# A change to a kernel

A Trainium2 kernel in raw Bass for eight cores. Each change is traced through the code before it is run; then its result is given, and at the end why.

## The inputs

From the reference program:

~~~python
D_MODEL = 1024
BATCH = 16
SEQ = 2048
DEPTH = 2
CHUNK = 64
N_MIXERS = 2
N_A = (DEPTH + 1) // 2
N_B = DEPTH // 2
CONV_W = 3
CONV_GROUPS = 16
HG_EXPAND = 128
HG_HEADS = D_MODEL // HG_EXPAND
HG_DV = D_MODEL // HG_HEADS
MEM_LEN = 256
X_HEADS = 4
X_HEAD_DIM = D_MODEL // X_HEADS
D_FF = ((8 * D_MODEL // 3 + 255) // 256) * 256
EPS = 1e-6
kernel_name = "hybrid_shortconv_hgrn2_memxattn"
def setup_inputs(seed: int = 0) -> dict:
    key = jax.random.key(seed)
    ks = jax.random.split(key, 24)
    d = D_MODEL
    def w(k, shape, fan_in):
        return jax.random.normal(k, shape, jnp.float32) * fan_in ** -0.5
    def gain(k, shape):
        return 1.0 + 0.02 * jax.random.normal(k, shape, jnp.float32)
    return {
        "x": jax.random.normal(ks[0], (BATCH, SEQ, d), jnp.float32),
        "mem": jax.random.normal(ks[1], (BATCH, MEM_LEN, d), jnp.float32),
        "norm_mix": gain(ks[2], (DEPTH, d)),
        "conv_w_in": w(ks[3], (N_A, d, 3 * d), d),
        "conv_w": w(ks[4], (N_A, CONV_W, d), CONV_W),
        "conv_w_out": w(ks[5], (N_A, d, d), d),
        "hgrn_w_in": w(ks[6], (N_B, d, 4 * d), d),
        "hgrn_w_out": w(ks[7], (N_B, d, d), d),
        "hgrn_norm": gain(ks[8], (N_B, d)),
        "hgrn_lb": 0.5 * jax.random.normal(ks[9], (DEPTH, d), jnp.float32),
        "norm_xattn": gain(ks[10], (DEPTH, d)),
        "norm_mem": gain(ks[11], (DEPTH, d)),
        "xattn_w_q": w(ks[12], (DEPTH, d, d), d),
        "xattn_w_kv": w(ks[13], (DEPTH, d, 2 * d), d),
        "xattn_w_o": w(ks[14], (DEPTH, d, d), d),
        "norm_ffn": gain(ks[15], (DEPTH, d)),
        "ffn_w_in": w(ks[16], (DEPTH, d, 2 * D_FF), d),
        "ffn_w_out": w(ks[17], (DEPTH, D_FF, d), D_FF),
        "final_norm": gain(ks[18], (d,)),
    }
~~~

## The kernel

This version passes the check below. Parts that the changes do not touch are left out, as marked.

~~~python
import numpy as np
from contextlib import ExitStack
import concourse.bass as bass
import concourse.mybir as mybir
from concourse.bass_utils import run_bass_kernel_spmd
F32 = mybir.dt.float32
BF16 = mybir.dt.bfloat16
ALU = mybir.AluOpType
AF = mybir.ActivationFunctionType
D = 1024
DFF = 2816
MEM = 256
EPS = 1e-6
NSLOT = 4
EPOCH = 4096
ENGINES = ("pe", "act", "dve", "pool", "sp")
class Op:
    __slots__ = ("eng", "fn", "reads", "writes", "dma", "idx", "waits", "signal", "count", "semkey")
# ... lines 19 to 21 left out
        self.reads = tuple(reads)
        self.writes = tuple(writes)
        self.dma = dma
# ... lines 25 to 28 left out
class Prog:
    def __init__(self):
        self.ops = []
    def add(self, eng, fn, reads=(), writes=(), dma=None):
# ... lines 33 to 36 left out
    def pe(self, fn, reads=(), writes=()):
        return self.add("pe", fn, reads, writes)
    def act(self, fn, reads=(), writes=()):
        return self.add("act", fn, reads, writes)
    def dve(self, fn, reads=(), writes=()):
        return self.add("dve", fn, reads, writes)
    def pool(self, fn, reads=(), writes=()):
        return self.add("pool", fn, reads, writes)
    def dma(self, q, stream, fn, reads=(), writes=()):
        return self.add(q, fn, reads, writes, dma=stream)
    def analyze(self, force_signal=()):
# ... lines 48 to 101 left out
        self.semkeys = list(cnt.keys())
# ... lines 103 to 119 left out
    def emit(self, sems, block, final_waits=()):
        per = {e: [o for o in self.ops if o.eng == e] for e in ENGINES}
        def run(name):
            def body(eng):
                for op in per[name]:
# ... lines 125 to 127 left out
                    if op.signal:
                        ins.then_inc(sems[op.semkey], 16 if op.dma is not None else 1)
                if name == "sp":
# ... lines 131 to 137 left out
        block.sync(run("sp"))
FFN_GROUPS = ((0, 8), (8, 8), (16, 6))
def layer_pieces(l):
    out = []
    if l % 2 == 0:
        j = l // 2
        for m in range(8):
            blocks = [("conv_w_in", j, 0, 8, sec * 1024 + m * 128, 128, sec * 128) for sec in range(3)]
            out.append(("conv_in", m, blocks))
        for p in range(2):
            out.append(("out", ("conv", p, 8), [("conv_w_out", j, 0, 8, p * 512, 512, 0)]))
    else:
        j = l // 2
        for p in range(4):
            for (s0, s1) in ((0, 1), (2, 3)):
                out.append(("gla", (p, s0), [("hgrn_w_in", j, 0, 8, s0 * 1024 + p * 256, 256, 0),
# ... lines 154 to 165 stand in the diff
            blocks = [("ffn_w_in", l, 0, 8, fa * 128, 128, 0),
                      ("ffn_w_in", l, 0, 8, fb * 128, 128, 128),
                      ("ffn_w_in", l, 0, 8, DFF + fa * 128, 128, 256),
                      ("ffn_w_in", l, 0, 8, DFF + fb * 128, 128, 384)]
            out.append(("ffn_in", 2 * q, blocks))
        for p in range(2):
            out.append(("out", ("ffn", p, nf), [("ffn_w_out", l, f0 * 128, nf, p * 512, 512, 0)]))
    return out
def all_pieces():
    res = []
    for l in range(2):
        res.append(layer_pieces(l))
    return res
def pack_weights(inputs):
    pcs = all_pieces()
    n = sum(len(p) for p in pcs)
    wp = np.zeros((n, 128, 8, 512), np.float32)
    j = 0
# ... lines 184 to 190 stand in the diff
    return wp.reshape(n, 128, 8 * 512)
def _fm(v):
    return np.asarray(v, np.float32).reshape(8, 128).T
CST_COLS = {}
def pack_consts(inputs):
    cols = []
    off = [0]
    def put(name, arr):
        CST_COLS[name] = (off[0], arr.shape[1])
        off[0] += arr.shape[1]
        cols.append(arr)
    for l in range(2):
        put("g_mix%d" % l, _fm(inputs["norm_mix"][l]))
        put("g_xa%d" % l, _fm(inputs["norm_xattn"][l]))
        put("g_mem%d" % l, _fm(inputs["norm_mem"][l]))
        put("g_ffn%d" % l, _fm(inputs["norm_ffn"][l]))
    put("g_fin", _fm(inputs["final_norm"]))
    put("gn", _fm(inputs["hgrn_norm"][0]))
    for jj in range(3):
        put("cw%d" % jj, _fm(inputs["conv_w"][0][jj]))
    for jj in range(2):
        put("lb%d" % jj, _fm(inputs["hgrn_lb"][jj]))
    return np.ascontiguousarray(np.concatenate(cols, axis=1))
def const_tables():
# ... lines 215 to 217 left out
    return np.ascontiguousarray(np.concatenate([ident, tri], axis=1))
def build_program(S, NSEQ, nsub=6, final=True):
    NT = S // 512
# ... lines 221 to 228 left out
    xd = nc.dram_tensor("xT", [NSEQ, D, S], F32, kind="ExternalInput").ap()
    md = nc.dram_tensor("memT", [NSEQ, D, MEM], F32, kind="ExternalInput").ap()
# ... lines 231 to 234 left out
    P = Prog()
    es = ExitStack()
    sb = lambda name, shape, dt: es.enter_context(nc.sbuf_tensor(name, shape, dt))
    xT = sb("xT_sb", [128, 8, S], F32)
    hT = sb("hT_sb", [128, 8, S], BF16)
    aT = sb("aT_sb", [128, 8, S], BF16)
    slots = [sb("slot%d" % i, [128, 8, 512], BF16) for i in range(NSLOT)]
    NF, NB = 11, 12
    big = sb("F_sb", [128, NF, 512], F32)
    Fp = [big[:, i, :] for i in range(NF)]
    car = sb("car", [128, 8, 2], F32)
    zcol = sb("zcol", [128, 1], F32)
    bsm = sb("B_sb", [128, NB, 512], BF16)
    Bp = [bsm[:, i, :] for i in range(NB)]
    cst = sb("cst_sb", [128, ncst], F32)
    ctab = big[:, 10, 0:256]
    identb = sb("identb", [128, 128], BF16)
    onesb = sb("onesb", [128, 128], BF16)
    maskb = sb("maskb", [128, 128], BF16)
    half = sb("half", [128, 8], F32)
    nhalf = sb("nhalf", [128, 8], F32)
    hbias = sb("hbias", [128, 8], F32)
    gqk = sb("gqk_sb", [128, 4, 1032], BF16)
    gq = [gqk[:, i, 0:1024].rearrange("p (h t) -> p h t", h=2) for i in range(2)]
    gk = [gqk[:, 2 + i, 0:1024].rearrange("p (h t) -> p h t", h=2) for i in range(2)]
    vcar = [gqk[:, i, 0:1028].bitcast(F32) for i in range(2)]
    gv = [bsm[:, 2 + 2 * i:4 + 2 * i, :] for i in range(2)]
    gkt = bsm[:, 6:8, :].rearrange("p a (b t) -> p (a b) t", b=4)
    gat = [Bp[8 + i].rearrange("p (j t) -> p j t", j=4) for i in range(2)]
    gT = sb("gT", [128, 256], F32)
    gU = sb("gU", [128, 256], F32)
    gTb = sb("gTb", [128, 4, 256], BF16)
# ... lines 267 to 272 stand in the diff
    def nps():
        r = ps_state["ring"]
        b = r[ps_state["n"] % len(r)]
        ps_state["n"] += 1
        return b
    def cc(name, c=None):
        o, n = CST_COLS[name]
        if c is None:
            return cst[:, o:o + n]
        return cst[:, o + c:o + c + 1]
    P.dma("sp", "cst0", lambda e: e.dma_start(out=cst[:], in_=cstd), writes=["cst"])
    P.dma("sp", "cst1", lambda e: e.dma_start(out=ctab, in_=ctabd), writes=[("F", 10)])
    P.dve(lambda e: e.tensor_copy(out=identb[:], in_=ctab[:, 0:128]), reads=[("F", 10)], writes=["identb"])
    P.dve(lambda e: e.tensor_copy(out=maskb[:], in_=ctab[:, 128:256]), reads=[("F", 10)], writes=["maskb"])
    P.dve(lambda e: e.memset(onesb[:], 1.0), writes=["onesb"])
    P.dve(lambda e: e.tensor_tensor(out=half[:], in0=cc("lb0"), in1=cc("lb1"), op=ALU.subtract),
          reads=["cst"], writes=["half"])
    P.act(lambda e: e.activation(out=half[:], in_=half[:], func=AF.Sigmoid), reads=["half"], writes=["half"])
    P.dve(lambda e: e.tensor_scalar(out=nhalf[:], in0=half[:], scalar1=-0.5, scalar2=None, op0=ALU.mult),
          reads=["half"], writes=["nhalf"])
    P.dve(lambda e: e.tensor_scalar(out=half[:], in0=half[:], scalar1=0.5, scalar2=None, op0=ALU.mult),
          reads=["half"], writes=["half"])
    P.dve(lambda e: e.tensor_scalar(out=hbias[:], in0=nhalf[:], scalar1=1.0, scalar2=None, op0=ALU.add),
          reads=["nhalf"], writes=["hbias"])
    P.dve(lambda e: e.memset(zcol[:], 0.0), writes=["zcol"])
    def xtok(c, tt):
        return ("x", c, tt)
    def htok(tt):
        return ("h", tt)
    def atok(c, tt):
        return ("a", c, tt)
    def norm_squares(src_fn, N, reads, btmps, cs):
        for c in cs:
            bi = btmps[c % len(btmps)]
            P.act(lambda e, c=c, bi=bi: e.activation(out=Bp[bi][:, 0:N], in_=src_fn(c), func=AF.Square),
                  reads=[reads(c)], writes=[("B", bi)])
    def norm_sums(pb, N, btmps, cs):
        for c in cs:
            bi = btmps[c % len(btmps)]
# ... lines 312 to 327 stand in the diff
        for c0 in range(0, 8, n):
            cs = range(c0, min(8, c0 + n))
            norm_squares(src_fn, N, reads, btmps, cs)
            norm_sums(pb, N, btmps, cs)
        norm_scale(src_fn, g_name, N, reads, out_fn, out_writes, ftmp, pb)
    pending = []
    def flush():
        while pending:
            pending.pop(0)()
    def norm_late(src_fn, g_name, N, reads, out_fn, out_writes, ftmp, after=None):
        btmps = list(range(8))
        norm_squares(src_fn, N, reads, btmps, range(8))
        def rest():
            pb = nps()
            norm_sums(pb, N, btmps, range(8))
            norm_scale(src_fn, g_name, N, reads, out_fn, out_writes, ftmp, pb)
            if after is not None:
                after()
        pending.append(rest)
    def out_stage(slot, stok, info, after_tile=None):
        _, p, nkc = info
        for tt in range(NT):
            ts = slice(tt * 512, (tt + 1) * 512)
            for mo in range(4):
                pb = nps()
                ca = p * 4 + mo
                for kc in range(nkc):
                    P.pe(lambda e, kc=kc, mo=mo, pb=pb, ts=ts: e.matmul(
                        psb[pb][:], lhsT=slot[:, kc, mo * 128:(mo + 1) * 128], rhs=aT[:, kc, ts],
                        start=(kc == 0), stop=(kc == nkc - 1)),
                        reads=[stok, atok(kc, tt)], writes=[("ps", pb)])
                P.dve(lambda e, ca=ca, pb=pb, ts=ts: e.tensor_tensor(out=xT[:, ca, ts], in0=psb[pb][:],
                                                                     in1=xT[:, ca, ts], op=ALU.add),
# ... lines 361 to 371 stand in the diff
        def hook(tt):
            if tt >= 1:
                norm_one(g_name, tt - 1)
            if tt == NT - 1:
                norm_one(g_name, tt, late)
        return hook
    vstate = {"n": 0}
    def conv_in(slot, stok, m, tts):
        for tt in tts:
            ts = slice(tt * 512, (tt + 1) * 512)
            k = vstate["n"] % 2
            vstate["n"] += 1
            vb, vtk = vcar[k], ("gq", k)
            if tt == 0:
# ... lines 386 to 389 left out
            for sec in range(3):
                pb = nps()
                pbs.append(pb)
                for kc in range(8):
                    P.pe(lambda e, kc=kc, sec=sec, pb=pb, ts=ts: e.matmul(
                        psb[pb][:], lhsT=slot[:, kc, sec * 128:(sec + 1) * 128], rhs=hT[:, kc, ts],
                        start=(kc == 0), stop=(kc == 7)),
                        reads=[stok, htok(tt)], writes=[("ps", pb)])
            pgb, pgc, pu = pbs
            fu, fz = 2 + (tt % 2), 4 + (tt % 2)
            P.act(lambda e, pu=pu, fu=fu: e.activation(out=Fp[fu], in_=psb[pu][:], func=AF.Copy),
                  reads=[("ps", pu)], writes=[("F", fu)])
# ... lines 402 to 407 left out
            P.act(lambda e, vb=vb, fz=fz, m=m: e.activation(out=Fp[fz], in_=vb[:, 2:514], func=AF.Copy,
                                                            scale=cc("cw2", m)),
# ... lines 410 to 421 left out
    def conv_stage(take, free, after):
        held = [take() for _ in range(4)]
        k = 0
        for tts in ((0, 1), (2,), (3,)):
            for m in range(4):
                for tt in tts:
                    conv_in(*held[m], m, (tt,))
# ... lines 429 to 431 left out
                if tts == (3,):
                    free()
        for m in range(4, 8):
            conv_in(*take(), m, range(NT))
            free()
    def ffn_in(slot, stok, lc0):
        for tt in range(NT):
            if tt == 1:
                flush()
            ts = slice(tt * 512, (tt + 1) * 512)
            for l2 in range(2):
                pa, pbk = nps(), nps()
                for (pb, co) in ((pa, l2 * 128), (pbk, 256 + l2 * 128)):
                    for kc in range(8):
                        P.pe(lambda e, kc=kc, pb=pb, co=co, ts=ts: e.matmul(
                            psb[pb][:], lhsT=slot[:, kc, co:co + 128], rhs=hT[:, kc, ts],
                            start=(kc == 0), stop=(kc == 7)),
                            reads=[stok, htok(tt)], writes=[("ps", pb)])
                fs = 6 + ((2 * tt + l2) % 2)
                lc = lc0 + l2
                P.act(lambda e, pa=pa, fs=fs: e.activation(out=Fp[fs], in_=psb[pa][:], func=AF.Silu),
                      reads=[("ps", pa)], writes=[("F", fs)])
# ... lines 454 to 552 stand in the diff
            P.dve(lambda e, i=i: e.memset(gat[i], 0.0), writes=[("B", 8 + i)])
        XF = bsm[:, 10:12, :].rearrange("p a b -> p (a b)").bitcast(F32)
        TH = ((0, 1), (2, 3))
        LB, EM = (4, 5), (6, 7)
        SQ = ((8, 9), (10, 11))
        units = [(p, tt) for p in range(4) for tt in range(NT)]
        wts = {}
        small = {"n": 0}
        def F(i):
            return XF if i == 11 else big[:, i, :]
        def ft(*ix):
            out = []
            for i in ix:
                out.extend([("B", 10), ("B", 11)] if i == 11 else [("F", i)])
            return out
# ... lines 568 to 571 left out
        def pair(ix):
            return big[:, ix[0]:ix[0] + 2, :]
        def heads(ap):
            return ap.rearrange("p (h t) -> p h t", h=2)
        def fm_block(u, s, col):
            p, tt = units[u]
            slot, stk = wts[p][s]
            ts = slice(tt * 512, (tt + 1) * 512)
            pb = nps()
            for kc in range(8):
# ... lines 582 to 597 left out
        def d_og(u, h):
            p, tt = units[u]
            ca = 2 * p + h
# ... lines 601 to 603 left out
        def d_i(u, i):
            p, tt = units[u]
            par = u % 2
            slot, stk = wts[p][1]
            pb = nps()
            for t2 in range(2):
                tk = slice(tt * 512 + (2 * i + t2) * 128, tt * 512 + (2 * i + t2 + 1) * 128)
# ... lines 611 to 617 left out
        def logs(u):
            p, tt = units[u]
            for h in range(2):
                hd = 2 * p + h
                P.act(lambda e, h=h, hd=hd: e.activation(out=F(LB[h]), in_=F(TH[u % 2][h]), func=AF.Ln,
                                                         scale=half[:, hd:hd + 1], bias=hbias[:, hd:hd + 1]),
# ... lines 624 to 645 left out
        def shift(u):
            g = u % 3
            lb = pair(LB)
            bb = gbm[g][:].rearrange("p h c -> p (h c)").unsqueeze(2).to_broadcast([128, 8, 128])
            lbv = lb.rearrange("p h (c t) -> p (h c) t", c=4)
            P.pool(lambda e: e.tensor_tensor(out=lbv, in0=lbv, in1=bb, op=ALU.subtract),
                   reads=ft(*LB) + [("gbm", g)], writes=ft(*LB))
# ... lines 653 to 672 left out
        def decay(u, c):
            g = u % 3
            dd = gdm[g][:, :, c].unsqueeze(2).to_broadcast([128, 2, 128])
# ... lines 676 to 684 left out
        def turn(u):
            par = u % 2
            pT = pss()
            pv = psb[pT][:].bitcast(BF16)
            for c in range(4):
                for h in range(2):
                    i = c * 2 + h
                    P.pe(lambda e, i=i, c=c, h=h: e.transpose(pv[:, i * 128:(i + 1) * 128],
                                                              gk[par][:, h, c * 128:(c + 1) * 128], identb[:]),
                         reads=[("gk", par), "identb"], writes=[("ps", pT)])
            P.act(lambda e: e.activation(out=bsm[:, 6:8, :].rearrange("p a b -> p (a b)"), in_=pv[:, 0:1024],
                                         func=AF.Copy),
                  reads=[("ps", pT)], writes=[("B", 6), ("B", 7)])
        def attn(u, i):
            par = u % 2
            pA = pss()
            for c2 in range(2):
                cs = slice((2 * i + c2) * 128, (2 * i + c2 + 1) * 128)
# ... lines 703 to 728 left out
        def reads_out(u, c):
            par, tt = u % 2, units[u][1]
            i, c2 = c // 2, c % 2
            po = 6 + i
# ... lines 733 to 756 left out
        def close(u, i):
# ... lines 758 to 762 left out
            tk = slice(tt * 512 + i * 256, tt * 512 + (i + 1) * 256)
            P.pool(lambda e: e.tensor_tensor(out=heads(F(r)), in0=aT[:, 2 * p:2 * p + 2, tk], in1=heads(F(r)), op=ALU.mult),
                   reads=[atok(2 * p, tt), atok(2 * p + 1, tt)] + ft(r), writes=ft(r))
        def finish(u, i):
            p, tt = units[u]
            r = EM[i]
            tk = slice(tt * 512 + i * 256, tt * 512 + (i + 1) * 256)
# ... lines 770 to 782 left out
        def period(n):
# ... lines 784 to 808 left out
            if m is not None:
                turn(m)
                attn(m, 0)
            if b is not None:
                finish(b, 0)
            if d is not None:
                scan(d, 0)
            if e is not None:
                d_f(e, 1)
            if n == -2:
                flush()
            if b is not None:
                sumsq(1)
            if m is not None:
                outer(m, 0)
            if b is not None:
                close(b, 1)
            if e is not None:
                e_f(e, 0)
                e_f(e, 1)
                d_q(e, 0)
            if m is not None:
                gain(m, 0)
                decay(m, 1)
            if d is not None:
                scan(d, 1)
                centre(d)
            if m is not None:
                outer(m, 1)
                reads_out(m, 0)
# ... lines 839 to 844 stand in the diff
                d_q(e, 1)
            if m is not None:
# ... lines 847 to 854 stand in the diff
                square(0)
                reads_out(m, 2)
                gain(m, 3)
            if e is not None:
                d_og(e, 1)
            if m is not None:
                sumsq(0)
                reads_out(m, 3)
        for n in range(-2, NU + 1):
            period(n)
        free(2)
        ps_state["ring"] = list(range(8))
# ... lines 867 to 873 stand in the diff
    xe_tok = [lambda c: htok(2), lambda c: ("F", 2 + c)]
    xe_all = [[htok(2), htok(3)], [("F", 2 + c) for c in range(8)]]
    def load_tile(seq, tt, reads=()):
        ts = slice(tt * 512, (tt + 1) * 512)
        P.dma("sp", "xin%d" % tt, lambda e: e.dma_start(out=xT[:, :, ts], in_=xv[seq][:, :, ts]),
              reads=list(reads), writes=[xtok(c, tt) for c in range(8)])
    def load_early(seq, tt):
        ts = slice(tt * 512, (tt + 1) * 512)
        P.dma("sp", "xe%d" % tt, lambda e: e.dma_start(out=xe[tt], in_=xv[seq][:, :, ts]), writes=xe_all[tt])
    def norm_early(tt):
        ts = slice(tt * 512, (tt + 1) * 512)
        norm_tile(lambda c: xe[tt][:, c, :], "g_mix0", 512, xe_tok[tt], lambda c: hT[:, c, ts], lambda c: htok(tt),
                  ftmp=tt % 2, btmps=list(range(8)))
    def load_first(seq):
        for c in range(8):
            P.dma("sp", "xc%d" % c, lambda e, c=c: e.dma_start(out=xT[:, c, 0:512], in_=xd[seq, c * 128:(c + 1) * 128, 0:512]),
                  writes=[xtok(c, 0)])
        load_tile(seq, 1)
        refill(reads=[xtok(0, 1)])
        for tt in range(2, NT):
            load_tile(seq, tt, reads=[("slot", 3)])
        for tt in range(2):
            norm_one("g_mix0", tt)
    for seq in range(NSEQ):
        if seq == 0:
            steps.append((None, lambda s, t: load_first(0)))
        def fin_args(tt):
            ts = slice(tt * 512, (tt + 1) * 512)
            return (lambda c: xT[:, c, ts], "g_fin", 512, lambda c: xtok(c, tt), lambda c: xT[:, c, ts],
                    lambda c: xtok(c, tt))
        def store(tt, seq=seq):
            ts = slice(tt * 512, (tt + 1) * 512)
            outs.append(P.dma("sp", "out%d" % tt, lambda e: e.dma_start(out=ov[seq][:, :, ts], in_=xT[:, :, ts]),
                              reads=[xtok(c, tt) for c in range(8)], writes=[("out", seq, tt)]))
        def fin_hook(tt, seq=seq, store=store, fin_args=fin_args):
            if tt == 0 and seq + 1 < NSEQ:
                norm_early(1)
            if tt >= 1:
                norm_tile(*fin_args(tt - 1), ftmp=tt % 2, btmps=list(range(8)))
                store(tt - 1)
            if tt == NT - 1:
                if seq + 1 < NSEQ:
                    def after():
                        store(tt)
                        for t2 in (2, 3, 0, 1):
                            load_tile(seq + 1, t2)
                    norm_late(*fin_args(tt), ftmp=10, after=after)
                else:
                    norm_tile(*fin_args(tt), ftmp=0, btmps=list(range(8)))
                    store(tt)
        def early_hook(tt):
            if tt == NT - 1:
                norm_early(0)
        subs = []
        for l in range(2):
            for j, (kind, info, _) in enumerate(pcs[l]):
                sub = SUBOF.get(kind)
                if kind == "out":
                    sub = {"conv": 0, "hgrn": 0, "xa": 1, "ffn": 2}[info[0]]
                gsub = l * 3 + sub
                if gsub >= nsub:
                    continue
                if not subs or subs[-1][0] != gsub:
                    subs.append((gsub, l, sub, []))
                subs[-1][3].append((pidx0[l] + j, kind, info))
        def gname_of(k):
            _, l, sub, _ = subs[k]
# ... lines 941 to 948 stand in the diff
                if kind == "conv_in":
                    gpieces.append(pi)
                    if len(gpieces) == 8:
                        after = {0: flush, 5: (lambda: norm_one("g_mix0", 2)), 9: (lambda: norm_one("g_mix0", 3))}
                        steps.append((tuple(gpieces), lambda take, free, after=after: conv_stage(take, free, after)))
                elif kind == "out":
                    hook = None
                    if last and last_sub:
# ... lines 957 to 970 stand in the diff
                elif kind == "ffn_in":
# ... lines 972 to 981 stand in the diff
                        steps.append((tuple(gpieces), gla_stage))
    order = []
    for st in steps:
        if st[0] is None:
            continue
        order.extend(st[0] if isinstance(st[0], tuple) else (st[0],))
    feed = {"issued": 0, "taken": 0, "freed": 0}
    def refill(reads=(), limit=None):
        while feed["issued"] < len(order) and feed["issued"] < (feed["freed"] + NSLOT if limit is None else limit):
            k = feed["issued"]
            pi, slot = order[k], slots[k % NSLOT]
            P.dma("pool", "w%d" % (k % NSLOT), lambda e, pi=pi, slot=slot: e.dma_start(
                out=slot[:].rearrange("p a b -> p (a b)"), in_=wpd[pi]), reads=list(reads), writes=[("slot", k % NSLOT)])
            feed["issued"] += 1
    def take():
        k = feed["taken"]
        feed["taken"] += 1
        return slots[k % NSLOT], ("slot", k % NSLOT)
    def free(n=1):
        feed["freed"] += n
        refill()
    refill(limit=1)
    for st in steps:
        if st[0] is None:
            st[1](None, None)
        elif isinstance(st[0], tuple):
            st[1](take, free)
        else:
            st[1](*take())
            free()
    P.analyze(force_signal=outs)
    sems = {k: es.enter_context(nc.semaphore("s_" + "_".join(str(x) for x in k))) for k in P.semkeys}
    fw = [(("dma", "out%d" % c), P.final_counts[("dma", "out%d" % c)]) for c in range(NT)]
    with nc.Block() as block:
        P.emit(sems, block, final_waits=fw)
# ... lines 1017 to 1019 left out
def kernel(**inputs):
    inputs = {k: np.asarray(v) for k, v in inputs.items()}
    x = inputs["x"]
    B, S, _ = x.shape
# ... lines 1024 to 1040 left out
~~~

## The check

Each version is built for the chip and then run in the instruction-level simulator with its race detector on. The run must end, and the outputs must be finite and agree with the reference within bounds. A version can fail by a data race, a semaphore race, a deadlock, NaN or inf, wrong values, a read of memory that it has not written, or a refusal by the build. The simulator fills memory that was never written with NaN and refuses most reads of bytes that still belong to an earlier tile.

## Change 1, to the kernel above

~~~diff
--- before.py
+++ after.py
@@ -154,12 +154,14 @@
                                              ("hgrn_w_in", j, 0, 8, s1 * 1024 + p * 256, 256, 256)]))
         for p in range(2):
             out.append(("out", ("hgrn", p, 8), [("hgrn_w_out", j, 0, 8, p * 512, 512, 0)]))
-    for p in range(4):
-        out.append(("xa_kv", p, [("xattn_w_kv", l, 0, 8, p * 512, 512, 0)]))
     for p in range(2):
-        out.append(("xa_q", p, [("xattn_w_q", l, 0, 8, p * 512, 512, 0)]))
+        out.append(("xa", ("k", p), [("xattn_w_kv", l, 0, 8, p * 512, 512, 0)]))
     for p in range(2):
-        out.append(("out", ("xa", p, 8), [("xattn_w_o", l, 0, 8, p * 512, 512, 0)]))
+        out.append(("xa", ("q", p), [("xattn_w_q^T", l, 0, 8, p * 512, 512, 0)]))
+    for p in range(2):
+        out.append(("xa", ("v", p), [("xattn_w_kv", l, 0, 8, 1024 + p * 512, 512, 0)]))
+    for p in range(2):
+        out.append(("xa", ("o", p), [("xattn_w_o", l, 0, 8, p * 512, 512, 0)]))
     for (f0, nf) in FFN_GROUPS:
         for q in range(nf // 2):
             fa, fb = f0 + 2 * q, f0 + 2 * q + 1
@@ -184,7 +186,9 @@
     for lp in pcs:
         for (_, _, blocks) in lp:
             for (wn, li, r0, nkc, c0, ncol, dc) in blocks:
-                w = inputs[wn][li]
+                w = inputs[wn.split("^")[0]][li]
+                if wn.endswith("^T"):
+                    w = w.T
                 blk = w[r0:r0 + nkc * 128, c0:c0 + ncol].reshape(nkc, 128, ncol).transpose(1, 0, 2)
                 wp[j, :, :nkc, dc:dc + ncol] = blk
             j += 1
@@ -267,6 +271,8 @@
     gbm = [sb("gbm%d" % i, [128, 2, 4], F32) for i in range(3)]
     gdm = [sb("gdm%d" % i, [128, 2, 4], F32) for i in range(3)]
     gcar = sb("gcar", [128, 2], F32)
+    xmx = [sb("xmx%d" % i, [128, 4], F32) for i in range(2)]
+    xden = [sb("xden%d" % i, [128, 4], F32) for i in range(2)]
     psb = [es.enter_context(nc.psum_tensor("ps%d" % i, [128, 512], F32)) for i in range(8)]
     ps_state = {"n": 0}
     ps_state["ring"] = list(range(8))
@@ -312,16 +318,20 @@
             P.pe(lambda e, c=c, bi=bi: e.matmul(psb[pb][:, 0:N], lhsT=onesb[:], rhs=Bp[bi][:, 0:N],
                                                 start=(c == 0), stop=(c == 7)),
                  reads=[("B", bi), "onesb"], writes=[("ps", pb)])
-    def norm_scale(src_fn, g_name, N, reads, out_fn, out_writes, ftmp, pb):
+    def norm_root(N, ftmp, pb):
         P.act(lambda e: e.activation(out=Fp[ftmp][:, 0:N], in_=psb[pb][:, 0:N], func=AF.Ln,
                                      bias=EPS, scale=1.0 / D),
               reads=[("ps", pb)], writes=[("F", ftmp)])
         P.act(lambda e: e.activation(out=Fp[ftmp][:, 0:N], in_=Fp[ftmp][:, 0:N], func=AF.Exp, scale=-0.5),
               reads=[("F", ftmp)], writes=[("F", ftmp)])
-        for c in range(8):
+    def norm_apply(src_fn, g_name, N, reads, out_fn, out_writes, ftmp, cs):
+        for c in cs:
             P.dve(lambda e, c=c: e.scalar_tensor_tensor(out=out_fn(c), in0=src_fn(c), scalar=cc(g_name, c),
                                                         in1=Fp[ftmp][:, 0:N], op0=ALU.mult, op1=ALU.mult),
                   reads=[reads(c), ("F", ftmp), "cst"], writes=[out_writes(c)])
+    def norm_scale(src_fn, g_name, N, reads, out_fn, out_writes, ftmp, pb):
+        norm_root(N, ftmp, pb)
+        norm_apply(src_fn, g_name, N, reads, out_fn, out_writes, ftmp, range(8))
     def norm_tile(src_fn, g_name, N, reads, out_fn, out_writes, ftmp, btmps):
         pb = nps()
         n = len(btmps)
@@ -361,11 +371,13 @@
                       reads=[("ps", pb), xtok(ca, tt)], writes=[xtok(ca, tt)])
             if after_tile is not None:
                 after_tile(tt)
+    def norm_args(g_name, tt):
+        ts = slice(tt * 512, (tt + 1) * 512)
+        return (lambda c: xT[:, c, ts], g_name, 512, lambda c: xtok(c, tt), lambda c: hT[:, c, ts], lambda c: htok(tt))
     def norm_one(g_name, tt, late=None):
-        ts = slice(tt * 512, (tt + 1) * 512)
-        args = (lambda c: xT[:, c, ts], g_name, 512, lambda c: xtok(c, tt), lambda c: hT[:, c, ts], lambda c: htok(tt))
+        args = norm_args(g_name, tt)
         if late is None:
-            norm_tile(*args, ftmp=tt % 2, btmps=list(range(8)))
+            norm_tile(*args, ftmp=9 + tt % 2, btmps=list(range(8)))
         else:
             norm_late(*args, ftmp=late)
     def lagged(g_name, late):
@@ -454,99 +466,177 @@
                 P.dve(lambda e, pbk=pbk, fs=fs, lc=lc, ts=ts: e.tensor_tensor(out=aT[:, lc, ts], in0=psb[pbk][:],
                                                                               in1=Fp[fs], op=ALU.mult),
                       reads=[("ps", pbk), ("F", fs)], writes=[atok(lc, tt)])
-    def memn_ap(c):
-        return Bp[c // 2][:, (c % 2) * 256:(c % 2) * 256 + 256]
-    def memn_tok(c):
-        return ("B", c // 2)
-    def kT_ap(dch):
-        return Bp[4 + dch // 2][:, (dch % 2) * 256:(dch % 2) * 256 + 256]
-    def kT_tok(dch):
-        return ("B", 4 + dch // 2)
-    def v_ap(mc, col0, n):
-        half = col0 // 512
-        return Bp[8 + mc * 2 + half][:, col0 % 512:col0 % 512 + n]
-    def v_tok(mc, col0):
-        return ("B", 8 + mc * 2 + col0 // 512)
-    def xa_pre(seq, l):
-        def mT(c):
-            return Fp[c // 2][:, (c % 2) * 256:(c % 2) * 256 + 256]
-        for c in range(8):
-            P.dma("sp", "mem%d" % c, lambda e, c=c: e.dma_start(out=mT(c), in_=md[seq, c * 128:(c + 1) * 128, :]),
-                  writes=[("F", c // 2)])
-        norm_tile(mT, "g_mem%d" % l, MEM, lambda c: ("F", c // 2),
-                  memn_ap, memn_tok, ftmp=8, btmps=[8, 9, 10, 11])
-    def xa_kv(slot, stok, p):
-        if p < 2:
-            for j in range(4):
-                dch = p * 4 + j
+    def bfview(ap, n):
+        return ap.rearrange("p a b -> p (a b)").bitcast(BF16).rearrange("p (c t) -> p c t", c=n)
+    memf = big[:, 0:4, :].rearrange("p a (b t) -> p (a b) t", b=2)
+    memn = bfview(big[:, 4:6, :], 8)
+    kT = bfview(big[:, 6:8, :], 8)
+    vT = bsm[:, 8:12, :].rearrange("p a (b t) -> p (a b) t", b=2)
+    Mh = aT[:, 0:4, :].rearrange("p a (b t) -> p (a b) t", b=2)
+    VW = aT[:, 4:8, :].rearrange("p a (b t) -> p (a b) t", b=2)
+    PT = [bfview(big[:, 4 * i:4 * i + 4, :], 8) for i in range(2)]
+    PT_tok = [[("F", 4 * i + j) for j in range(4)] for i in range(2)]
+    Ex = [big[:, 8:10, :].rearrange("p a b -> p (a b)"),
+          gqk[:, 0:2, :].rearrange("p a b -> p (a b)")[:, 0:2048].bitcast(F32)]
+    Ex_tok = [[("F", 8), ("F", 9)], [("gq", 0), ("gq", 1)]]
+    Pn = [gqk[:, 2 + i, 0:1024] for i in range(2)]
+    def m_tok(c):
+        return [atok(c // 2, 2 * (c % 2)), atok(c // 2, 2 * (c % 2) + 1)]
+    def w_tok(j):
+        return m_tok(8 + j)
+    def xa_mem(seq):
+        mv = md[seq].rearrange("(c p) t -> p c t", p=128)
+        P.dma("sp", "mem", lambda e: e.dma_start(out=memf, in_=mv), writes=[("F", i) for i in range(4)])
+    def xa_memnorm(l):
+        norm_tile(lambda c: memf[:, c, :], "g_mem%d" % l, MEM, lambda c: ("F", c // 2),
+                  lambda c: memn[:, c, :], lambda c: ("F", 4 + c // 4), ftmp=8, btmps=[8, 9, 10, 11])
+    def copy_out(k, out, src, scale, reads, writes):
+        if k % 2 == 0:
+            P.act(lambda e: e.activation(out=out, in_=src, func=AF.Copy, scale=scale), reads=reads, writes=writes)
+        elif scale == 1.0:
+            P.dve(lambda e: e.tensor_copy(out=out, in_=src), reads=reads, writes=writes)
+        else:
+            P.dve(lambda e: e.tensor_scalar(out=out, in0=src, scalar1=scale, scalar2=None, op0=ALU.mult),
+                  reads=reads, writes=writes)
+    def xa_chan(slot, stok, p, dst, dtok, scale):
+        for jj in range(2):
+            pb = nps()
+            for k2 in range(2):
+                j = jj * 2 + k2
+                for kc in range(8):
+                    P.pe(lambda e, kc=kc, j=j, k2=k2: e.matmul(
+                        psb[pb][:, k2 * 256:(k2 + 1) * 256], lhsT=slot[:, kc, j * 128:(j + 1) * 128], rhs=memn[:, kc, :],
+                        start=(kc == 0 and k2 == 0), stop=(kc == 7 and k2 == 1)),
+                        reads=[stok, ("F", 4), ("F", 5)], writes=[("ps", pb)])
+            d0 = p * 4 + jj * 2
+            copy_out(jj, dst[:, d0:d0 + 2, :].rearrange("p a b -> p (a b)"), psb[pb][:], scale, [("ps", pb)], dtok(d0))
+    def xa_fold(slot, stok, p):
+        for cq in range(4):
+            c = p * 4 + cq
+            for hp in range(2):
                 pb = nps()
-                for kc in range(8):
-                    P.pe(lambda e, kc=kc, j=j, pb=pb: e.matmul(psb[pb][:, 0:MEM], lhsT=slot[:, kc, j * 128:(j + 1) * 128],
-                                                             rhs=memn_ap(kc), start=(kc == 0), stop=(kc == 7)),
-                         reads=[stok, memn_tok(kc)], writes=[("ps", pb)])
-                P.act(lambda e, pb=pb, dch=dch: e.activation(out=kT_ap(dch), in_=psb[pb][:, 0:MEM], func=AF.Copy),
-                      reads=[("ps", pb)], writes=[kT_tok(dch)])
-        else:
-            col0 = (p - 2) * 512
-            for mc in range(2):
-                pb = nps()
-                for kc in range(8):
-                    P.pe(lambda e, kc=kc, mc=mc, pb=pb: e.matmul(
-                        psb[pb][:], lhsT=memn_ap(kc)[:, mc * 128:(mc + 1) * 128], rhs=slot[:, kc, :],
-                        start=(kc == 0), stop=(kc == 7)),
-                        reads=[stok, memn_tok(kc)], writes=[("ps", pb)])
-                P.act(lambda e, pb=pb, mc=mc, col0=col0: e.activation(out=v_ap(mc, col0, 512), in_=psb[pb][:],
-                                                                      func=AF.Copy),
-                      reads=[("ps", pb)], writes=[v_tok(mc, col0)])
-    def xa_q(slot, stok, p):
-        for tt in range(NT):
+                for h2 in range(2):
+                    h = hp * 2 + h2
+                    for dd in range(2):
+                        P.pe(lambda e, h=h, h2=h2, dd=dd: e.matmul(
+                            psb[pb][:, h2 * 256:(h2 + 1) * 256], lhsT=slot[:, 2 * h + dd, cq * 128:(cq + 1) * 128],
+                            rhs=kT[:, 2 * h + dd, :], start=(h2 == 0 and dd == 0), stop=(h2 == 1 and dd == 1)),
+                            reads=[stok, ("F", 6), ("F", 7)], writes=[("ps", pb)])
+                copy_out(hp, Mh[:, c, hp * 512:(hp + 1) * 512], psb[pb][:], 1.0, [("ps", pb)], m_tok(c))
+    def xa_vw(slot, stok, p):
+        for j in range(8):
+            h, mc = j // 2, j % 2
+            pb = nps()
+            for dd in range(2):
+                P.pe(lambda e, dd=dd: e.matmul(
+                    psb[pb][:], lhsT=vT[:, 2 * h + dd, mc * 128:(mc + 1) * 128], rhs=slot[:, 2 * h + dd, :],
+                    start=(dd == 0), stop=(dd == 1)),
+                    reads=[stok, ("B", 8 + h)], writes=[("ps", pb)])
+            copy_out(j, VW[:, j, p * 512:(p + 1) * 512], psb[pb][:], 1.0, [("ps", pb)], w_tok(j))
+    def xa_stage(take, free, g_next):
+        S_BANKS, T_BANKS, O_BANKS = [0, 1, 2, 3], [4, 5], [6, 7]
+        ps_state["ring"] = list(range(8))
+        scale = 1.0 / 16.0
+        for p in range(2):
+            xa_chan(*take(), p, kT, lambda d0: [("F", 6 + d0 // 4)], scale)
+            free()
+        for p in range(2):
+            xa_fold(*take(), p)
+            free()
+            if p == 0:
+                flush()
+        NS = 4 * NT
+        nout = {"n": 0}
+        def scores(k):
+            e_i = k % 2
+            tt = k // 4
+            tk = slice(k * 128, (k + 1) * 128)
+            for hp in range(2):
+                pb = S_BANKS[2 * e_i + hp]
+                for c in range(8):
+                    P.pe(lambda e, c=c, hp=hp, pb=pb: e.matmul(
+                        psb[pb][:], lhsT=hT[:, c, tk], rhs=Mh[:, c, hp * 512:(hp + 1) * 512],
+                        start=(c == 0), stop=(c == 7)),
+                        reads=[htok(tt)] + m_tok(c), writes=[("ps", pb)])
+            for hp in range(2):
+                pb = S_BANKS[2 * e_i + hp]
+                P.dve(lambda e, hp=hp, pb=pb: e.tensor_reduce(
+                    out=xmx[e_i][:, 2 * hp:2 * hp + 2], in_=psb[pb][:].rearrange("p (h t) -> p h t", h=2),
+                    axis=mybir.AxisListType.X, op=ALU.max, negate=True),
+                    reads=[("ps", pb)], writes=[("xmx", e_i, hp)])
+                for h2 in range(2):
+                    h = 2 * hp + h2
+                    P.act(lambda e, h=h, h2=h2, pb=pb: e.activation(
+                        out=Ex[e_i][:, h * 256:(h + 1) * 256], in_=psb[pb][:, h2 * 256:(h2 + 1) * 256], func=AF.Exp,
+                        bias=xmx[e_i][:, h:h + 1], scale=1.0, accum_out=xden[e_i][:, h:h + 1]),
+                        reads=[("ps", pb), ("xmx", e_i, hp)], writes=Ex_tok[e_i] + [("xden", e_i)])
+        def normalise(k):
+            e_i = k % 2
+            P.dve(lambda e: e.reciprocal(out=xden[e_i][:], in_=xden[e_i][:]), reads=[("xden", e_i)],
+                  writes=[("xden", e_i)])
+            rb = xden[e_i][:].unsqueeze(2).to_broadcast([128, 4, 256])
+            P.pool(lambda e: e.tensor_tensor(out=Pn[e_i].rearrange("p (h t) -> p h t", h=4),
+                                             in0=Ex[e_i].rearrange("p (h t) -> p h t", h=4), in1=rb, op=ALU.mult),
+                   reads=Ex_tok[e_i] + [("xden", e_i)], writes=[("gk", e_i)])
+        def turn(k):
+            e_i, tt, s_ = k % 2, k // 4, k % 4
+            pb = T_BANKS[k % 2]
+            pv = psb[pb][:].bitcast(BF16)
+            for j in range(8):
+                P.pe(lambda e, j=j: e.transpose(pv[:, j * 128:(j + 1) * 128], Pn[e_i][:, j * 128:(j + 1) * 128], identb[:]),
+                     reads=[("gk", e_i), "identb"], writes=[("ps", pb)])
+            P.act(lambda e: e.activation(out=PT[tt % 2][:, :, s_ * 128:(s_ + 1) * 128],
+                                         in_=pv[:, 0:1024].rearrange("p (j t) -> p j t", j=8), func=AF.Copy),
+                  reads=[("ps", pb)], writes=PT_tok[tt % 2])
+        def emit_out(tt, q):
             ts = slice(tt * 512, (tt + 1) * 512)
-            for j in range(4):
-                pb = nps()
-                for kc in range(8):
-                    P.pe(lambda e, kc=kc, j=j, pb=pb, ts=ts: e.matmul(
-                        psb[pb][:], lhsT=slot[:, kc, j * 128:(j + 1) * 128], rhs=hT[:, kc, ts],
-                        start=(kc == 0), stop=(kc == 7)),
-                        reads=[stok, htok(tt)], writes=[("ps", pb)])
-                P.act(lambda e, pb=pb, j=j: e.activation(out=Bp[j], in_=psb[pb][:], func=AF.Copy),
-                      reads=[("ps", pb)], writes=[("B", j)])
-            for hh in range(2):
-                head = 2 * p + hh
-                fpt = 4 + hh
-                PT = Fp[fpt].bitcast(BF16)
-                for mc in range(2):
-                    pb = nps()
-                    for jj in range(2):
-                        dabs = head * 2 + jj
-                        P.pe(lambda e, jj=jj, mc=mc, pb=pb, dabs=dabs, hh=hh: e.matmul(
-                            psb[pb][:], lhsT=kT_ap(dabs)[:, mc * 128:(mc + 1) * 128], rhs=Bp[2 * hh + jj],
-                            start=(jj == 0), stop=(jj == 1)),
-                            reads=[kT_tok(dabs), ("B", 2 * hh + jj)], writes=[("ps", pb)])
-                    P.act(lambda e, pb=pb, mc=mc, PT=PT: e.activation(out=PT[:, mc * 512:(mc + 1) * 512], in_=psb[pb][:],
-                                                                      func=AF.Exp, scale=1.0 / 16.0),
-                          reads=[("ps", pb)], writes=[("F", fpt)])
-                pd = nps()
-                for mc in range(2):
-                    P.pe(lambda e, mc=mc, pd=pd, PT=PT: e.matmul(psb[pd][:], lhsT=onesb[:],
-                                                                 rhs=PT[:, mc * 512:(mc + 1) * 512],
-                                                                 start=(mc == 0), stop=(mc == 1)),
-                         reads=[("F", fpt), "onesb"], writes=[("ps", pd)])
-                frd = 6 + hh
-                P.act(lambda e, pd=pd, frd=frd: e.activation(out=Fp[frd], in_=psb[pd][:], func=AF.Ln),
-                      reads=[("ps", pd)], writes=[("F", frd)])
-                P.act(lambda e, frd=frd: e.activation(out=Fp[frd], in_=Fp[frd], func=AF.Exp, scale=-1.0),
-                      reads=[("F", frd)], writes=[("F", frd)])
-                for jj in range(2):
-                    dabs = head * 2 + jj
-                    po = nps()
-                    for mc in range(2):
-                        P.pe(lambda e, mc=mc, po=po, PT=PT, head=head, jj=jj: e.matmul(
-                            psb[po][:], lhsT=v_ap(mc, head * 256 + jj * 128, 128),
-                            rhs=PT[:, mc * 512:(mc + 1) * 512], start=(mc == 0), stop=(mc == 1)),
-                            reads=[("F", fpt), v_tok(mc, head * 256 + jj * 128)], writes=[("ps", po)])
-                    P.dve(lambda e, po=po, frd=frd, dabs=dabs, ts=ts: e.tensor_tensor(
-                        out=aT[:, dabs, ts], in0=psb[po][:], in1=Fp[frd], op=ALU.mult),
-                        reads=[("ps", po), ("F", frd)], writes=[atok(dabs, tt)])
+            for ca in (2 * q, 2 * q + 1):
+                pb = O_BANKS[nout["n"] % 2]
+                nout["n"] += 1
+                for j in range(8):
+                    P.pe(lambda e, j=j, ca=ca, pb=pb: e.matmul(
+                        psb[pb][:], lhsT=VW[:, j, ca * 128:(ca + 1) * 128], rhs=PT[tt % 2][:, j, :],
+                        start=(j == 0), stop=(j == 7)),
+                        reads=PT_tok[tt % 2] + w_tok(j), writes=[("ps", pb)])
+                P.dve(lambda e, ca=ca, pb=pb: e.tensor_tensor(out=xT[:, ca, ts], in0=psb[pb][:], in1=xT[:, ca, ts],
+                                                              op=ALU.add),
+                      reads=[("ps", pb), xtok(ca, tt)], writes=[xtok(ca, tt)])
+            a = norm_args(g_next, tt)
+            norm_squares(a[0], 512, a[3], list(range(8)), (2 * q, 2 * q + 1))
+        LAG = 2
+        for k in range(NS + LAG + 4):
+            if k < NS:
+                scores(k)
+            if 2 <= k < 6:
+                ps_state["ring"] = O_BANKS
+                if k < 4:
+                    xa_chan(*take(), k - 2, vT, lambda d0: [("B", 8 + d0 // 2)], 1.0)
+                else:
+                    xa_vw(*take(), k - 4)
+                free()
+            n = k - 4 - LAG
+            if n >= 0:
+                emit_out(n // 4, n % 4)
+            if LAG - 1 <= k < NS + LAG - 1:
+                normalise(k - LAG + 1)
+            if LAG <= k < NS + LAG:
+                turn(k - LAG)
+            m = n - 4
+            if m >= 0:
+                tt = m // 4
+                a = norm_args(g_next, tt)
+                if m % 4 == 0:
+                    pb = T_BANKS[k % 2] if k >= NS + LAG else T_BANKS[(k + 1) % 2]
+                    norm_sums(pb, 512, list(range(8)), range(8))
+                    norm_root(512, 10, pb)
+                norm_apply(*a, 10, (2 * (m % 4), 2 * (m % 4) + 1))
+        ps_state["ring"] = list(range(8))
+        def rest():
+            a = norm_args(g_next, NT - 1)
+            pb = nps()
+            norm_sums(pb, 512, list(range(8)), range(8))
+            norm_scale(*a, 9, pb)
+        pending.append(rest)
     def gla_stage(take, free):
         ps_state["ring"] = [0, 1, 2]
         for i in range(2):
@@ -839,6 +929,8 @@
                 attn(m, 1)
                 gain(m, 1)
                 decay(m, 2)
+            if d is not None:
+                shift(d)
             if b is not None:
                 finish(b, 1)
             if e is not None:
@@ -847,8 +939,6 @@
                 reads_out(m, 1)
                 gain(m, 2)
                 decay(m, 3)
-            if d is not None:
-                shift(d)
             if e is not None:
                 d_og(e, 0)
             if m is not None:
@@ -867,7 +957,7 @@
     steps = []
     outs = []
     pidx0 = [0, len(pcs[0])]
-    SUBOF = {"conv_in": 0, "gla": 0, "xa_kv": 1, "xa_q": 1, "ffn_in": 2}
+    SUBOF = {"conv_in": 0, "gla": 0, "xa": 1, "ffn_in": 2}
     xv = [xd[q].rearrange("(c p) t -> p c t", p=128) for q in range(NSEQ)]
     ov = [od[q].rearrange("(c p) t -> p c t", p=128) for q in range(NSEQ)]
     xe = [hT[:, :, 1024:2048].bitcast(F32), big[:, 2:10, :]]
@@ -941,8 +1031,6 @@
             return ["g_mix%d", "g_xa%d", "g_ffn%d"][sub] % l
         for k, (gsub, l, sub, plist) in enumerate(subs):
             last_sub = (k == len(subs) - 1)
-            if sub == 1:
-                steps.append((None, lambda s, t, seq=seq, l=l: xa_pre(seq, l)))
             gpieces = []
             for ip, (pi, kind, info) in enumerate(plist):
                 last = (ip == len(plist) - 1)
@@ -957,14 +1045,12 @@
                         hook = fin_hook
                     elif last:
                         g = gname_of(k + 1)
-                        if sub == 0:
-                            def hook(tt, g=g):
-                                if tt >= 1:
-                                    norm_one(g, tt - 1)
-                                if tt == NT - 1:
-                                    norm_one(g, tt)
-                        else:
-                            hook = lagged(g, 9 if sub == 1 else 7)
+                        hook = lagged(g, 9 if sub == 0 else 7)
+                    elif sub == 0:
+                        steps.append((None, lambda s, t, seq=seq: xa_mem(seq)))
+                        def hook(tt, l=l):
+                            if tt == NT - 1:
+                                xa_memnorm(l)
                     elif last_sub and ip == len(plist) - 2 and seq + 1 < NSEQ:
                         hook = early_hook
                     steps.append((pi, lambda s, t, info=info, hook=hook: out_stage(s, t, info, hook)))
@@ -972,10 +1058,10 @@
                     steps.append((pi, lambda s, t, lc0=info: ffn_in(s, t, lc0)))
                     if last_sub and ip + 1 < len(plist) and plist[ip + 1][1] == "out" and ip == len(plist) - 3 and seq + 1 < NSEQ:
                         steps.append((None, lambda s, t, seq=seq: (load_early(seq + 1, 0), load_early(seq + 1, 1))))
-                elif kind == "xa_kv":
-                    steps.append((pi, lambda s, t, p=info: xa_kv(s, t, p)))
-                elif kind == "xa_q":
-                    steps.append((pi, lambda s, t, p=info: xa_q(s, t, p)))
+                elif kind == "xa":
+                    gpieces.append(pi)
+                    if len(gpieces) == 8:
+                        steps.append((tuple(gpieces), lambda take, free, g=gname_of(k + 1): xa_stage(take, free, g)))
                 elif kind == "gla":
                     gpieces.append(pi)
                     if len(gpieces) == 8:
~~~

### Trace

**1. The hunks in order.**
- `layer_pieces`: pieces become `xa` k, q, v, o, two each; q uses `xattn_w_q^T`.
- `pack_weights`: strips `^T` and transposes.
- `xmx`, `xden`: four [128,4] F32 tiles.
- `norm_scale` is split into `norm_root` and `norm_apply`.
- `norm_one`: `ftmp` becomes `9 + tt % 2`, so F9/F10.
- The xa functions are replaced. memf is F0-3, memn F4-5, kT F6-7, vT B8-11, Mh aT chunks 0-3, VW aT chunks 4-7, PT F0-3 and F4-7, Ex F8-9 and gq, Pn gk. `xa_chan`, `xa_fold` and `xa_vw` take banks from `nps()`; the loop uses banks 0-3, 4-5 and 6-7.
- `shift(d)` moves earlier within the gla period.
- The schedule gains `xa_mem`/`xa_memnorm` on the first out piece of sub 0, and an eight-piece `xa_stage`.

**2. Weights.** The q slot holds `w.T[kc*128.., p*512..]`, so rows are query dims and columns are model channels. `xa_fold` contracts over `2*h+dd` and takes columns `cq*128`, with c = p*4+cq. The intended algebra, scores = h·(Wq kT), holds, and the 1/16 is applied to kT. Eight pieces are taken: 2 k, 2 q, then v at k=2,3 and o at k=4,5. This closes.

**3. View shapes.** memf: 4×512 F32 gives 8×256. memn: 1024 F32 gives 2048 bf16 as 8×256. `Mh[:, c]` lies in aT chunk c//2, half c%2, which `m_tok` names with two tile tokens. Ex[1] takes 2048 of the 2064 bf16 in gqk rows 0-1, under tokens gq0 and gq1; Pn has rows 2 and 3. These agree with their tokens.

**4. Reuse of F.** PT[0] first overwrites F0-3 at k=2 (`turn(0)`); memf was consumed by `xa_memnorm`. PT[1] overwrites F4-7 at k=6; the last memn read is the v piece at k=3, and the last kT read is in the folds. F10 serves `norm_root`; ctab was consumed in setup. The late norm holds B0-7 and F9 until `flush()` after the first fold, and scores on tile 3 begin at k=12. These close.

**5. When do the lambdas run?** `P.pe(fn, ...)` stores an Op with an `fn` slot. `emit` has `def body(eng): for op in per[name]:` followed by `ins.then_inc(...)`. The call itself is in left-out lines, but the engine argument `eng` exists only inside the block body, so each `lambda e` runs there, after all tracing. A name not captured as a default therefore has its final value in that function call. The unchanged `out_stage` accordingly binds `kc=kc, mo=mo, pb=pb, ts=ts`.

**6. `xa_chan` against that rule.** The code is `for jj in range(2): pb = nps()` and then `lambda e, kc=kc, j=j, k2=k2: e.matmul(psb[pb][...]`. Is `pb` captured? No. It is a local reassigned by the loop, so at emission both jj groups write the second bank. The declared token, `writes=[("ps", pb)]`, is evaluated at tracing and is the right one per group. `copy_out(jj, ..., psb[pb][:], ...)` also receives its AP at tracing. So for p=0, if the banks are b0 and b1, the 32 matmuls all go to b1; the ACT copy for jj=0 reads b0, which holds an older result. kT chunks 0,1 and 4,5 are then wrong.

**7. `xa_fold`.** The lambda is `lambda e, h=h, h2=h2, dd=dd:` and uses `psb[pb]` and `cq*128`. Both `pb` and `cq` are late: all 8 groups (cq 0..3, hp 0..1) write the eighth bank with cq=3. Only the eighth copy reads a bank that this call wrote.

**8. Does this break ordering, or only values?** Waits come from tokens, so a physical write to another bank has no wait for that bank's reader. After fold p=0, `flush()` runs `rest`: `pb = nps()` takes some bank g, `norm_sums` writes g, and `norm_root` makes ACT read g with Ln. Fold p=1 then allocates the next eight ring entries: g+1, g+2, …, g+7 and g again (ring of 8). Its final `pb` is g, so its first group, declared on g+1, physically writes g.

The first group's declared hazards are bank g+1 (last read by a fold p=0 copy), the slot, and F6/F7 (kT). None is the Ln of bank g. PE comes straight from the norm's last matmul into that group. ACT must start Ln only after that same last matmul. So a PE write and an ACT read of bank g, same partitions, have no order between them. Only the eighth group has a declared wait on the reader of g.

**9. Might some other wait cover it?** The q slot of p=1 is filled by a pool DMA whose slot hazard is against earlier PE reads, not this Ln. kT was finished before fold p=0. The copies of fold p=0 precede Ln in ACT's queue, so waiting on them says nothing about Ln. The suspicion stands. The Trainium skill's PSUM page says that a TensorE write and a ScalarE access on one bank and quadrant are not arbitrated by the hardware and raise a collision.

**10. `xa_vw`.** Its lambda binds only `dd`; `pb`, `h` and `mc` are late, so every group uses h=3, mc=1 and the last bank. With ring [6,7], eight allocations alternate x,y and end on y. Group j=1 is copied from y by DVE. Group j=2, declared on x, waits only for the copy of j=0 and then writes y. This is a second unordered pair, DVE read against PE write.

**11. Remaining code.** `scores` and `emit_out` bind `pb=pb`. In `turn` and `normalise`, `pb`, `pv`, `rb`, `e_i` are assigned once per call, so late lookup is harmless. `copy_out` uses parameters only. `norm_sums(pb, ...)` in the k loop gets pb as a parameter. Pool's multiply reads SBUF only, as it must. `shift(d)` moved up still follows `centre(d)`, and its reads and writes are tokened. The new tiles `xmx` and `xden` hold 64 bytes per partition.

**12. Weighing.** Values would also be wrong: kT, Mh and VW come from stale banks and wrong indices. That would be seen only at the final comparison. The unordered PE write against ACT's Ln in the first xattn, and then the DVE pair in `xa_vw`, arise during the run on every schedule, because no wait exists. No NaN source appears, since the stale banks hold finite older results. The forecast is a data race on PSUM, with wrong values as the runner-up.

Verdict before the run: it fails with a data race (chance of passing: 3 in 100).

### Result

The version failed with a data race.

~~~text
PsumBankConflict: PSUM bank conflict (core 0): PE WRITE(ps3) and the earlier DVE READ(ps3) both use PSUM bank 3, partitions 0-31, and nothing orders them: the earlier instruction is DVE instruction #221 and engine PE is only synchronized with DVE instructions through #212.
Prior Instruction I-27189 : DVE TensorTensor out=[dt.float32@xT_sb_set+9728:[[16384, 128], [1, 512]]] in=[dt.float32@ps3_set:[[512, 128], [1, 512]], dt.float32@xT_sb_set+9728:[[16384, 128], [1, 512]]] op=AluOpType.add  update:S[s_eng_dve_0]++1
Current Instruction I-1337 :  PE Matmult out=[dt.float32@ps3_set:[[512, 128], [1, 256]]] in=[dt.bfloat16@F_sb_set+4096:[[11264, 128], [1, 256]], dt.bfloat16@slot3_set:[[4096, 128], [1, 128]]] start_tensor_calc=True stop_tensor_calc=False tile_size=(128, 128) tile_position=(0, 0) 
~~~

## Trying a fix

Step 6 found this in `xa_chan`; steps 7 and 10 name its kin. With slot3 (p=1) the groups declare banks 2 and 3, but late `pb` sends the first to ps3, while DVE #221, out_stage's tile-3 add, may still read it. PE has waited only through #212.

~~~diff
--- before.py
+++ after.py
@@ -505,5 +505,5 @@
                 j = jj * 2 + k2
                 for kc in range(8):
-                    P.pe(lambda e, kc=kc, j=j, k2=k2: e.matmul(
+                    P.pe(lambda e, kc=kc, j=j, k2=k2, pb=pb: e.matmul(
                         psb[pb][:, k2 * 256:(k2 + 1) * 256], lhsT=slot[:, kc, j * 128:(j + 1) * 128], rhs=memn[:, kc, :],
                         start=(kc == 0 and k2 == 0), stop=(kc == 7 and k2 == 1)),
@@ -519,5 +519,5 @@
                     h = hp * 2 + h2
                     for dd in range(2):
-                        P.pe(lambda e, h=h, h2=h2, dd=dd: e.matmul(
+                        P.pe(lambda e, h=h, h2=h2, dd=dd, cq=cq, pb=pb: e.matmul(
                             psb[pb][:, h2 * 256:(h2 + 1) * 256], lhsT=slot[:, 2 * h + dd, cq * 128:(cq + 1) * 128],
                             rhs=kT[:, 2 * h + dd, :], start=(h2 == 0 and dd == 0), stop=(h2 == 1 and dd == 1)),
@@ -529,5 +529,5 @@
             pb = nps()
             for dd in range(2):
-                P.pe(lambda e, dd=dd: e.matmul(
+                P.pe(lambda e, dd=dd, h=h, mc=mc, pb=pb: e.matmul(
                     psb[pb][:], lhsT=vT[:, 2 * h + dd, mc * 128:(mc + 1) * 128], rhs=slot[:, 2 * h + dd, :],
                     start=(dd == 0), stop=(dd == 1)),
@@ -616,4 +616,9 @@
                 free()
             n = k - 4 - LAG
+            m = n - 4
+            if m >= 0 and m % 4 == 0:
+                pb = T_BANKS[k % 2] if k >= NS + LAG else T_BANKS[(k + 1) % 2]
+                norm_sums(pb, 512, list(range(8)), range(8))
+                norm_root(512, 10, pb)
             if n >= 0:
                 emit_out(n // 4, n % 4)
@@ -622,12 +627,7 @@
             if LAG <= k < NS + LAG:
                 turn(k - LAG)
-            m = n - 4
             if m >= 0:
                 tt = m // 4
                 a = norm_args(g_next, tt)
-                if m % 4 == 0:
-                    pb = T_BANKS[k % 2] if k >= NS + LAG else T_BANKS[(k + 1) % 2]
-                    norm_sums(pb, 512, list(range(8)), range(8))
-                    norm_root(512, 10, pb)
                 norm_apply(*a, 10, (2 * (m % 4), 2 * (m % 4) + 1))
         ps_state["ring"] = list(range(8))
~~~

Binding `pb`, `cq`, `h` and `mc` makes each matmul use its declared bank and intended slices. A hidden value fault is mended too: at n=4, 8 and 12 `emit_out` put the next tile's squares in B0 and B1 before `norm_sums` read them; the sums now come first. Tokens still order banks, F10 and B0 to B7, and no space is added. Left-out wait logic and the error bounds remain the risk. Chance of passing: 87 in 100.

The patched version passed the check.

The run confirms that the patched program passes: the reported conflict is gone and the values are within bounds. The patched version was not run on a chip. The bindings cure the fault: each matmul writes the bank that its token names, and no part of the change is given up. A helper taking `pb` as a parameter, as `norm_sums` does, would also do. The `xa_fold` and `xa_vw` bindings and the earlier `norm_sums` were not tested alone.

## Why change 1 failed

A name that a recorded lambda does not bind is looked up when `emit` runs it, while its token is fixed at recording, and waits follow the token. The rule comes from the code. Before the change each matmul of `xa_kv` and `xa_q` bound its bank, as `pb=pb`, `pd=pd` or `po=po`. On a chip, overlap would be a PSUM collision by the Trainium skill's PSUM page, and the values are wrong regardless (not run).

The trace in hindsight. Steps 5 and 6 decided it: late lookup of `pb` against a token fixed while tracing. The trace placed the race later. Step 6 drew only wrong values from `xa_chan`, and step 12 named "the unordered PE write against ACT's Ln" as the race met during the run; the reported pair is earlier, DVE against PE. The pairs of steps 8 and 10 follow from the same late lookup, but no run shows them; the patched version binds those names. Step 11 passed over the further value fault that the try's forecast names, in the order of `emit_out` and `norm_sums`; the patched version mends it, and no run shows it alone. Step 9 places all copies of fold p=0 in ACT's queue, but `copy_out(hp, ...)` sends those of hp=1 to DVE, the one that reads bank g+1 among them; a wait on that copy says nothing about Ln either, so the step's conclusion is unaffected. Left-out dependency code lies under the ordering claims.

To carry over. When operations are recorded as lambdas and emitted later, compare each lambda's free loop names with the token fixed at recording, and follow the calls whose physical bank differs from the declared one, in program order, to the first where no wait covers that bank's last reader: here the second k piece, since the first already writes an undeclared bank without a report.
